# A change to a kernel

A Trainium2 kernel in raw Bass. Each change is traced through the code before it is run; then its result is given, and at the end why.

## The inputs

From the reference program:

~~~python
D_MODEL = 2048
BATCH = 1
SEQ = 1024
DEPTH = 1
CHUNK = 64
EPS = 1e-6
NEG = -1e30
A_HEADS = 16
A_HEAD_DIM = 64
A_WIDTH = A_HEADS * A_HEAD_DIM
A_PREV = 8
REL_CLIP = 128
B_Q_HEADS = 16
B_KV_HEADS = 2
B_GROUP = B_Q_HEADS // B_KV_HEADS
B_HEAD_DIM = 64
B_WIDTH = B_Q_HEADS * B_HEAD_DIM
B_KV_WIDTH = B_KV_HEADS * B_HEAD_DIM
WINDOW = 128
B_PREV = WINDOW // CHUNK - 1
T5_BUCKETS = 32
T5_MAX_DIST = 128
IN_WIDTHS = [A_WIDTH, A_WIDTH, A_WIDTH, A_WIDTH,
             B_WIDTH, B_KV_WIDTH, B_KV_WIDTH, B_WIDTH,
             D_MODEL, D_MODEL]
IN_COLS = sum(IN_WIDTHS)
kernel_name = "hybrid_chunked_relbias_swa_sink_gated_merge"
_drawn_inputs = setup_inputs
def setup_inputs(seed: int = 0) -> dict:
    key = jax.random.key(seed)
    ks = jax.random.split(key, 10)
    f32 = jnp.float32
    return {
        "x": jax.random.normal(ks[0], (BATCH, SEQ, D_MODEL), f32),
        "norm_gain": 1.0 + 0.01 * jax.random.normal(ks[1], (D_MODEL,), f32),
        "w_in": jax.random.normal(ks[2], (D_MODEL, IN_COLS), f32) * D_MODEL ** -0.5,
        "rel_bias_a": 0.1 * jax.random.normal(ks[3], (A_HEADS, 2 * REL_CLIP + 1), f32),
        "t5_bias": 0.1 * jax.random.normal(ks[4], (T5_BUCKETS, B_Q_HEADS), f32),
        "sinks_b": 0.5 * jax.random.normal(ks[5], (B_Q_HEADS,), f32),
        "w_branch_a": jax.random.normal(ks[6], (A_WIDTH, D_MODEL), f32) * A_WIDTH ** -0.5,
        "w_branch_b": jax.random.normal(ks[7], (B_WIDTH, D_MODEL), f32) * B_WIDTH ** -0.5,
        "w_out": jax.random.normal(ks[8], (D_MODEL, D_MODEL), f32) * D_MODEL ** -0.5,
        "final_gain": 1.0 + 0.01 * jax.random.normal(ks[9], (D_MODEL,), f32),
    }
def setup_inputs(seed=0):
    import zlib
    import numpy as np
    out = dict(_drawn_inputs(seed))
    spreads = {}
    factors = {'norm_gain': 8.0, 'rel_bias_a': 8.0, 't5_bias': 8.0, 'sinks_b': 8.0, 'final_gain': 5.57}
    for name, (base, spread) in spreads.items():
        noise = np.random.default_rng([zlib.crc32(name.encode()), seed]).standard_normal(out[name].shape)
        drawn = base * np.exp(spread * noise) if base else spread * noise
        out[name] = __import__('jax').numpy.asarray(drawn.astype(out[name].dtype))
    for name, factor in factors.items():
        out[name] = (out[name] * factor).astype(out[name].dtype)
    return out
~~~

## The kernel

This version passes the check below. Parts that the changes do not touch are left out, as marked.

~~~python
import math
from contextlib import ExitStack
import numpy as np
import concourse.bass as bass
from concourse import mybir
F32 = mybir.dt.float32
F32R = mybir.dt.float32r
ALU = mybir.AluOpType
ACT = mybir.ActivationFunctionType
AX = mybir.AxisListType
P = 128
HALF = 512
NEG = -1e30
EPS = 1e-6
D_MODEL, SEQ, CHUNK = 2048, 1024, 64
HEADS, HEAD_DIM = 16, 64
KV_HEADS = 2
A_PREV, B_PREV = 8, 1
REL_CLIP = 128
T5_BUCKETS, T5_MAX_DIST = 32, 128
WIDTH = HEADS * HEAD_DIM
KV_WIDTH = KV_HEADS * HEAD_DIM
PAIRS = HEADS // 2
KT = D_MODEL // P
QT = SEQ // P
SPAN = A_PREV * CHUNK // P + 1
PIECE = 8
COLS = PIECE * P
EXT = 3 * P
BIAS_ROWS = 2 * P
IN_WIDTHS = [WIDTH, WIDTH, WIDTH, WIDTH, WIDTH, KV_WIDTH, KV_WIDTH, WIDTH, D_MODEL, D_MODEL]
STARTS = [sum(IN_WIDTHS[:i]) // P for i in range(len(IN_WIDTHS))]
QA, KA, VA, ZA, QB, KB, VB, ZB, GA, GB = STARTS
GATES = 2 * D_MODEL // P
A_GATES, B_GATES = 2, 1
A_TILES = 4 + A_GATES
B_TILES = 2 + B_GATES
TAIL_TILES = GATES - PAIRS * (A_GATES + B_GATES)
OUT_BLOCKS = D_MODEL // HALF
A_PIECES = 2 * A_TILES
B_PIECES = 2 * B_TILES
AT_B0 = PAIRS * A_PIECES
AT_B = AT_B0 + 4
AT_TAIL = AT_B + PAIRS * B_PIECES
AT_MERGE = AT_TAIL + 2 * TAIL_TILES
AT_OUT = AT_MERGE + 2 * KT
PIECES = AT_OUT + OUT_BLOCKS * KT // 2
PER_PIECE = PIECE * 2 * 3
BLOCK = KT // 2
GROUP = QT // 2
AT_LAST = PIECES - BLOCK
USES = PIECES + BLOCK
A_LEAD, B_LEAD = 3, 1
A_STEPS, B_STEPS = 2 * QT, QT
A_SLOTS = A_LEAD + A_STEPS + 2
B_SLOTS = B_LEAD + B_STEPS + 2
def in_tile_order():
    order = []
    for p in range(PAIRS):
        order += [VA + p, QA + p, KA + p, ZA + p] + [GA + A_GATES * p + j for j in range(A_GATES)]
    order += [VB, KB]
    for p in range(PAIRS):
        order += [QB + p, ZB + p] + [GA + A_GATES * PAIRS + B_GATES * p + j for j in range(B_GATES)]
    order += [GA + (A_GATES + B_GATES) * PAIRS + j for j in range(TAIL_TILES)]
    return order
def t5_bucket(rel_pos):
    nb = T5_BUCKETS // 2
    ret = (rel_pos > 0).astype(np.int32) * nb
    n = np.abs(rel_pos)
    exact = nb // 2
    large = exact + (np.log(np.maximum(n, 1) / exact) / np.log(T5_MAX_DIST / exact) * (nb - exact)).astype(np.int32)
    return (ret + np.where(n < exact, n, np.minimum(large, nb - 1))).astype(np.int32)
def selections():
    rel = 2 * P - 1 - np.arange(EXT)
    row = np.clip(rel, -REL_CLIP, REL_CLIP) + REL_CLIP - 1
    a = np.zeros((BIAS_ROWS, EXT), np.float32)
    n = np.arange(EXT)
    used = n < EXT - 1
    a[row[used], n[used]] = 1
    a[BIAS_ROWS - 1] -= used
    b = np.zeros((T5_BUCKETS, EXT), np.float32)
    b[t5_bucket(-rel)[used], n[used]] = 1
    return a, b
def masks():
    q = np.arange(P)[:, None] // CHUNK
    k = np.arange(2 * P)[None, :] // CHUNK - 2
    out = []
    for prev in (A_PREV, B_PREV):
        out.append(np.where((k <= q) & (k >= q - prev), 0.0, NEG).astype(np.float32))
    return np.stack(out, 1)
def at(i, per, base):
    return base if i is None else i * per + base
ROUND_TILES = A_TILES
ROUND_PAIRS_B = 2
B0_TILE, B_TILE = AT_B0 // 2, AT_B // 2
TAIL_TILE = AT_TAIL // 2
assert B_TILES * ROUND_PAIRS_B == ROUND_TILES and B0_TILE % 2 == B_TILE % 2 == TAIL_TILE % 2 == 0
def build(nc, x, gain, final_gain, weights, table_a, table_b, sinks, sel_a, sel_b, mask, ident_in, out):
    gates_dram = nc.dram_tensor("gates_dram", (GATES, P, SEQ), F32, kind="Internal").ap()
    gated_dram = nc.dram_tensor("gated_dram", (2 * PAIRS, P, SEQ), F32, kind="Internal").ap()
    bias_dram = nc.dram_tensor("bias_dram", (2, HEADS, P, 2 * P), F32, kind="Internal").ap()
    ext_dram = nc.dram_tensor("ext_dram", (2, HEADS, EXT), F32, kind="Internal").ap()
    with ExitStack() as ctx:
        place = [640]
        def sb(name, shape, dt=F32, where=None):
            size = 4 * math.prod(shape[1:])
            size += -size % 32
            start = place[0] if where is None else where[0]
            if where is None:
                place[0] += size
            else:
                where[0] += size
            return nc.alloc_sbuf_tensor_at(name, shape, dt, offset=start)
        def sem(name):
            return ctx.enter_context(nc.semaphore(name))
# ... lines 116 to 128 left out
        def over(name, shape, dt, tensor_at):
            return nc.alloc_sbuf_tensor_at(name, shape, dt, offset=tensor_at)
# ... lines 131 to 147 left out
        sel_a_sb = over("sel_a_sb", [P, 2, EXT], F32, sig_at)
        table_a_sb = over("table_a_sb", [P, 2, HEADS], F32, masks_at)
# ... lines 150 to 168 left out
        ps = ctx.enter_context(nc.psum_tensor("ps", [P, 8, HALF], F32))
        flat = ps[:, :, :].rearrange("p b n -> p (b n)")
        TURN = 3
        S = flat[:, 3 * HALF:5 * HALF]
        T = flat[:, 5 * HALF:7 * HALF]
        O = flat[:, 7 * HALF:8 * HALF]
# ... lines 175 to 245 left out
        BIASED_A = 2 * QT + 2 * (QT - SPAN + 1)
        def spans(t):
            return min(t + 1, SPAN)
        def raw_wait(eng, i, per, g):
            eng.wait_ge(raw_ready[g % 2], at(i, 8 * per, 16 * (g // 2 + 1)))
        def split_hi(act, i, per, g):
            raw_wait(act, i, per, g)
            if g >= 2 or i is not None:
                act.wait_ge(piece_used, at(i, per, g - 1))
            nc.scalar.activation(w_hi[:, g % 2], raw[:, g % 2], ACT.Copy).then_inc(hi_ready, 1)
        def split_lo(dve, i, per, g):
            dve.wait_ge(hi_ready, at(i, per, g + 1))
            nc.vector.tensor_tensor(w_lo[:, g % 2], raw[:, g % 2], w_hi[:, g % 2].bitcast(F32),
                                    ALU.subtract).then_inc(lo_ready, 1)
        def bank(tile, h):
            return (2 * tile + h) % TURN
        def merge_bank(tile, branch, half):
            return 4 * tile + 2 * (1 - branch) + half
        def project(pe, i, per, g, tile, first, last):
            b = g % 2
            if first >= last:
                return
            for n in range(first, last):
                h, k, m = n // (3 * PIECE), n // 3 % PIECE, n % 3
                if n == 0:
                    pe.wait_ge(lo_ready, at(i, per, g + 1))
                if b == 0 and n % (3 * PIECE) == 0 and (i is not None or 2 * tile + h >= TURN):
                    pe.wait_ge(bank_taken[bank(tile, h)], at(i, per // TURN, (2 * tile + h) // TURN))
                w, a = ((w_hi, act_hi), (w_hi, act_lo), (w_lo, act_hi))[m]
                kt = PIECE * b + k
                mm = nc.tensor.matmul(ps[:, bank(tile, h)], w[:, b, k * P:(k + 1) * P],
                                      a[:, kt, h * HALF:(h + 1) * HALF],
                                      start=(kt == 0 and m == 0), stop=(kt == KT - 1 and m == 2))
                if n == PER_PIECE - 1:
                    mm.then_inc(piece_used, 1)
                elif b and n == 3 * PIECE - 1:
                    mm.then_inc(half_summed, 1)
        def taken(eng, i, tile, h, per=2 * ROUND_TILES):
            eng.wait_ge(bank_taken[bank(tile, h)], at(i, per // TURN, (2 * tile + h) // TURN + 1))
        def half_done(eng, i, tile, h, per=2 * ROUND_TILES):
            if h == 0:
                eng.wait_ge(half_summed, at(i, per // 2, tile + 1))
            else:
                eng.wait_ge(piece_used, at(i, per, 2 * tile + 2))
        def a_step(s):
            t, a = s // 2, s % 2
            return t, a, (SPAN + 1 - spans(t)) * P
        def a_scores(pe, i, n0, s):
# ... lines 294 to 300 left out
            for lo, hi in ((c0, 4 * P), (max(c0, 4 * P), 6 * P)):
# ... lines 302 to 304 left out
                for j, k in enumerate((k_hi2, k_lo2)):
                    mm = nc.tensor.matmul(S[:, lo:hi], q_stack[:, a, t * P:(t + 1) * P],
                                          k[:, a, keys + lo:keys + hi], start=(j == 0), stop=(j == 1))
            mm.then_inc(scores_ready, 1)
        def a_softmax(dve, i, n0, s, b0):
            t, a, c0 = a_step(s)
# ... lines 311 to 322 left out
        def a_exp(act, i, n0, s):
            t, a, c0 = a_step(s)
            act.wait_ge(max_ready, at(i, A_STEPS, n0 + s + 1))
            nc.scalar.activation(probs[:, s % 2, :6 * P - c0], S[:, c0:6 * P], ACT.Exp,
                                 bias=neg_max[:, 2 * a:2 * a + 1],
                                 accum_out=exp_sum[:, 2 * a:2 * a + 1]).then_inc(exp_ready, 1)
        def a_normalise(dve, i, n0, s):
            t, a, c0 = a_step(s)
            inv = exp_inv[:, 2 * a:2 * a + 1]
            dve.wait_ge(exp_ready, at(i, A_STEPS, n0 + s + 1))
            nc.vector.reciprocal(inv, exp_sum[:, 2 * a:2 * a + 1]).then_inc(inv_ready, 1)
            dve.wait_ge(inv_ready, at(i, A_STEPS, n0 + s + 1))
            nc.vector.tensor_scalar(probs[:, s % 2, :6 * P - c0], probs[:, s % 2, :6 * P - c0], inv, None,
                                    ALU.mult).then_inc(probs_ready, 1)
        def a_turn(pe, i, n0, s):
            t, a, c0 = a_step(s)
            pe.wait_ge(probs_ready, at(i, A_STEPS, n0 + s + 1))
            if s == 0:
                pe.wait_ge(v_ready, at(i, 1, 1))
            if i is not None or n0 + s:
                pe.wait_ge(pT_ready, at(i, A_STEPS, n0 + s))
            for j in range(spans(t)):
                tr = nc.tensor.transpose(T[:, j * P:(j + 1) * P], probs[:, s % 2, j * P:(j + 1) * P], ident[:, :])
            tr.then_inc(turned, 1)
        def turned_hi(act, i, per, n, cols):
            act.wait_ge(turned, at(i, per, n + 1))
            if i is not None or n >= 2:
                act.wait_ge(pv_ready, at(i, per, n - 1))
            nc.scalar.activation(pT[:, n % 2, 0, cols], T[:, cols], ACT.Copy).then_inc(pT_hi_ready, 1)
        def turned_lo(dve, i, per, n, cols):
            dve.wait_ge(pT_hi_ready, at(i, per, n + 1))
            nc.vector.tensor_tensor(pT[:, n % 2, 1, cols], T[:, cols], pT[:, n % 2, 0, cols].bitcast(F32),
                                    ALU.subtract).then_inc(pT_ready, 1)
        def a_values(pe, i, n0, s):
            t, a, c0 = a_step(s)
            pe.wait_ge(pT_ready, at(i, A_STEPS, n0 + s + 1))
            if i is not None or n0 + s:
                pe.wait_ge(o_taken, at(i, A_STEPS, n0 + s))
            for j in range(spans(t)):
                mm = nc.tensor.matmul(O[:, :2 * P].rearrange("p (r n) -> p r n", r=2),
                                      v_parts[:, t + 1 - spans(t) + j, a].rearrange("p h d -> p (h d)"),
                                      pT[:, s % 2, :, j * P:(j + 1) * P],
                                      start=(j == 0), stop=(j == spans(t) - 1))
            mm.then_inc(pv_ready, 1)
        def o_half(n):
            return slice(n % 2 * HEAD_DIM, (n % 2 + 1) * HEAD_DIM)
        def o_rest(act, i, per, n, cols):
            act.wait_ge(pv_ready, at(i, per, n + 1))
            if i is not None or n >= 2:
                act.wait_ge(o_added, at(i, per, n - 1))
            nc.scalar.activation(o_sum[o_half(n), :cols], O[HEAD_DIM:, :cols], ACT.Copy).then_inc(rest_ready, 1)
        def o_take(dve, i, per, n, cols):
            dve.wait_ge(rest_ready, at(i, per, n + 1))
            nc.vector.tensor_tensor(o_sum[o_half(n), :cols], O[:HEAD_DIM, :cols], o_sum[o_half(n), :cols], ALU.add)\
                .then_inc(o_taken, 1)
        def oT_add(pool, i, per, n, heads, t, pairs, m):
            pool.wait_ge(o_taken, at(i, per, n + 1))
            if n % (A_STEPS if m == 1 else B_STEPS) == 0 and (i is not None or pairs):
                pool.wait_ge(gated_stored, at(i, 16 * m, 16 * pairs))
            for j, a in enumerate(heads):
                c, low = j * P, (len(heads) + j) * P
                last = nc.gpsimd.tensor_tensor(
                    oT[a * HEAD_DIM:(a + 1) * HEAD_DIM, t * P:(t + 1) * P], o_sum[o_half(n), c:c + P],
                    o_sum[o_half(n), low:low + P], ALU.add)
            last.then_inc(o_added, 1)
        def b_scores(pe, i, n0, s, kv, q_tile):
# ... lines 389 to 395 left out
            for a in range(2):
                for j, k in enumerate((k_hi2, k_lo2)):
                    mm = nc.tensor.matmul(S[:, a * HALF + c0:a * HALF + 2 * P], q_stack[:, a, s * P:(s + 1) * P],
                                          k[:, kv, keys + c0:keys + 2 * P], start=(j == 0), stop=(j == 1))
            mm.then_inc(scores_ready, 1)
        SB = S.rearrange("p (a n) -> p a n", a=2)
        def b_softmax(dve, i, n0, s, pair):
# ... lines 403 to 442 left out
        def b_turn(pe, i, n0, s):
            n = n0 + s
            if s == 0:
                pe.wait_ge(v_ready, PAIRS + 1)
            pe.wait_ge(probs_ready, at(i, 2 * B_STEPS, n + 1))
            pe.wait_ge(pT_ready, at(i, 2 * B_STEPS, n))
            for j in range(0 if s else 1, 2):
                for a in range(2):
                    tr = nc.tensor.transpose(T[:, (2 * j + a) * P:(2 * j + a + 1) * P],
                                             probs[:, n % 2, (2 * a + j) * P:(2 * a + j + 1) * P], ident[:, :])
            tr.then_inc(turned, 1)
        def b_cols(s):
            return slice(0 if s else 2 * P, 4 * P)
        def b_values(pe, i, n0, s, kv):
            n = n0 + s
            pe.wait_ge(pT_ready, at(i, 2 * B_STEPS, n + 1))
            pe.wait_ge(o_taken, at(i, 2 * B_STEPS, n))
            for j in range(0 if s else 1, 2):
                mm = nc.tensor.matmul(O.rearrange("p (r n) -> p r n", r=2),
                                      v_parts[:, s - 1 + j, kv].rearrange("p h d -> p (h d)"),
                                      pT[:, n % 2, :, 2 * j * P:2 * (j + 1) * P],
                                      start=(j == (0 if s else 1)), stop=(j == 1))
            mm.then_inc(pv_ready, 1)
        def q_hi(act, i, tile, h):
            half_done(act, i, tile, h)
            for a in range(2):
                last = nc.scalar.activation(q_stack[0:64, a, h * HALF:(h + 1) * HALF],
                                            ps[a * 64:a * 64 + 64, bank(tile, h)], ACT.Copy,
                                            scale=HEAD_DIM ** -0.5)
            last.then_inc(part_hi, 1)
        def q_lo(dve, i, n, tile, h):
            dve.wait_ge(part_hi, at(i, 4, n))
            for a in range(2):
                last = nc.vector.scalar_tensor_tensor(
                    q_stack[64:128, a, h * HALF:(h + 1) * HALF], ps[a * 64:a * 64 + 64, bank(tile, h)],
                    HEAD_DIM ** -0.5, q_stack[0:64, a, h * HALF:(h + 1) * HALF].bitcast(F32),
                    ALU.mult, ALU.subtract)
            last.then_inc(bank_taken[bank(tile, h)], 1)
        def k_hi(act, i, tile, h):
            half_done(act, i, tile, h)
            for a in range(2):
                last = nc.scalar.activation(k_hi2[0:64, a, h * HALF:(h + 1) * HALF],
                                            ps[a * 64:a * 64 + 64, bank(tile, h)], ACT.Copy)
            last.then_inc(part_hi, 1)
        def k_lo(dve, i, n, tile, h):
            dve.wait_ge(part_hi, at(i, 4, n))
            for a in range(2):
                last = nc.vector.tensor_tensor(
                    k_lo2[0:64, a, h * HALF:(h + 1) * HALF], ps[a * 64:a * 64 + 64, bank(tile, h)],
                    k_hi2[0:64, a, h * HALF:(h + 1) * HALF].bitcast(F32), ALU.subtract)
            last.then_inc(bank_taken[bank(tile, h)], 1)
        def k_double(dve, i, tile):
            for h in range(2):
                taken(dve, i, tile, h)
            for k in (k_hi2, k_lo2):
                last = nc.vector.tensor_copy(k[64:128, :, :], k[0:64, :, :])
            last.then_inc(k_doubled, 1)
        def v_copy(dve, i, tile, h):
            half_done(dve, i, tile, h)
            if i is not None or tile:
                dve.wait_ge(gated_ready, at(i, 1, tile // ROUND_TILES))
            nc.vector.tensor_copy(vT[:, h * HALF:(h + 1) * HALF], ps[:, bank(tile, h)])\
                .then_inc(bank_taken[bank(tile, h)], 1)
        def v_turn(pe, i, tile, pairs):
            for h in range(2):
                taken(pe, i, tile, h)
            if i is not None or pairs:
                pe.wait_ge(pT_ready, at(i, A_STEPS, A_STEPS * pairs))
            for t in range(QT):
                tr = nc.tensor.transpose(T[:, t * P:(t + 1) * P], vT[:, t * P:(t + 1) * P], ident[:, :])
            tr.then_inc(v_turned, 1)
        v_view = v_parts[:, :, :, :, :].rearrange("p t a h d -> p (t a) h d")
        T_view = T.rearrange("p (m d) -> p m d", d=HEAD_DIM)
        def v_hi(act, i, n):
            act.wait_ge(v_turned, at(i, 1, n + 1))
            nc.scalar.activation(v_view[:, :, 0, :], T_view, ACT.Copy).then_inc(v_hi_ready, 1)
        def v_lo(dve, i, n):
            dve.wait_ge(v_hi_ready, at(i, 1, n + 1))
            nc.vector.tensor_tensor(v_view[:, :, 1, :], T_view, v_view[:, :, 0, :].bitcast(F32),
                                    ALU.subtract).then_inc(v_ready, 1)
        def z_take(act, i, tile, h, pairs, m):
            half_done(act, i, tile, h)
            if i is not None or pairs:
                act.wait_ge(gated_ready, at(i, m, pairs))
            nc.scalar.activation(z_raw[:, h * HALF:(h + 1) * HALF], ps[:, bank(tile, h)], ACT.Copy)\
                .then_inc(bank_taken[bank(tile, h)], 1)
        def z_sigmoid(act, i, tile):
            for h in range(2):
                taken(act, i, tile, h)
            nc.scalar.activation(vT[:, :], z_raw[:, :], ACT.Sigmoid).then_inc(z_sig_ready, 1)
        def gate_take(act, i, tile, h, gates, m, per=2 * ROUND_TILES):
            half_done(act, i, tile, h, per)
            if i is not None or gates:
                act.wait_ge(gate_stored[h], at(i, 16 * m, 16 * gates))
            nc.scalar.activation(sig[:, h], ps[:, bank(tile, h)], ACT.Copy)\
                .then_inc(bank_taken[bank(tile, h)], 1)
        def gate_store(act, i, tile, gate, per_gate, h):
            taken(act, i, tile, h)
            act.dma_start(gates_dram[at(i, per_gate, gate), :, h * HALF:(h + 1) * HALF], sig[:, h])\
                .then_inc(gate_stored[h], 16)
        def gate_pair(pool, i, pairs, m, z_tile, n):
            for h in range(2):
                taken(pool, i, z_tile, h)
            pool.wait_ge(o_added, at(i, A_STEPS, n))
            nc.gpsimd.tensor_tensor(oT[:, :], oT[:, :], z_raw[:, :], ALU.mult).then_inc(z_applied, 1)
            pool.wait_ge(z_applied, at(i, m, pairs + 1))
            pool.wait_ge(z_sig_ready, at(i, m, pairs + 1))
            nc.gpsimd.tensor_tensor(oT[:, :], oT[:, :], vT[:, :], ALU.mult).then_inc(gated_ready, 1)
        def pair_store(sp, i, m, pairs):
            sp.wait_ge(gated_ready, at(i, m, pairs + 1))
            sp.dma_start(gated_dram[at(i, m, pairs)], oT[:, :]).then_inc(gated_stored, 16)
        def mask_bias(pool, i, mixer, loads, per, n):
            pool.wait_ge(bias_ready, at(i, per, loads))
            for a in range(2):
                last = nc.gpsimd.tensor_tensor(bias[:, a], bias[:, a], masks_sb[:, mixer], ALU.add)
            last.then_inc(bias_masked, 1)
        def slot_tasks(slots, tiles):
            total = tiles * 2 * PER_PIECE
            def after(products):
                return next(s for s in range(slots + 1) if s * total // slots >= products)
            splits = {after(c * PER_PIECE): c for c in range(2 * tiles)}
            takes = {after((4 * m + 3 + h) * PER_PIECE // 2): (m, h) for m in range(tiles) for h in range(2)}
            assert len(splits) == 2 * tiles and len(takes) == 2 * tiles
            return splits, takes
        A_LATE, B_LATE = 1 + A_GATES, 1 + B_GATES
        A_SPLITS, A_TAKES = slot_tasks(A_SLOTS, A_LATE)
        B_SPLITS, B_TAKES = slot_tasks(B_SLOTS, B_LATE)
        A_FIRST, B_FIRST = A_PIECES - 2 * A_LATE, B_PIECES - 2 * B_LATE
        PER = 2 * ROUND_TILES
        GATES_BEFORE_B = PAIRS * A_GATES
        B_ROUNDS = PAIRS // KV_HEADS // ROUND_PAIRS_B
        A_DONE = PAIRS * A_STEPS
        def slot_share(pe, i, slot, slots, tiles, g0):
            total = tiles * 2 * PER_PIECE
            first, last = slot * total // slots, (slot + 1) * total // slots
            for c in range(2 * tiles):
                project(pe, i, PER, g0 + c, (g0 + c) // 2, max(first - c * PER_PIECE, 0),
                        min(last - c * PER_PIECE, PER_PIECE))
        def b_rounds():
            for kv in range(KV_HEADS):
                yield kv, kv * (PAIRS // KV_HEADS)
        block = ctx.enter_context(nc.Block())
        @block.sync
        def _(sp):
            def load_x(t):
                sp.dma_start(x_sb[:, t, :], x[0, t * P:(t + 1) * P, :]).then_inc(x_ready[t], 16)
            def load(i, per, g):
                if g >= 2:
                    sp.wait_ge(lo_ready, at(i, per, g - 1))
                piece = at(i, per, g if g < PIECES else g - BLOCK)
                sp.dma_start(raw[:, g % 2], weights[piece]).then_inc(raw_ready[g % 2], 16)
            load_x(0)
            sp.dma_start(ident[:, :], ident_in).then_inc(ident_ready, 16)
            sp.dma_start(gain_sb[:, :], gain).then_inc(gain_ready, 16)
            for t in range(1, 4):
                load_x(t)
            load(None, 0, 0)
            load_x(4)
            load_x(5)
            load(None, 0, 1)
            load_x(6)
            load_x(7)
            sp.dma_start(table_a_sb[:, :, :], table_a).then_inc(tables_ready, 16)
            sp.dma_start(sel_a_sb[:, :, :], sel_a).then_inc(tables_ready, 16)
            sp.dma_start(table_b_sb[:, :], table_b).then_inc(tables_ready, 16)
            sp.dma_start(sel_b_sb[:, :], sel_b).then_inc(tables_ready, 16)
            def windows(c):
# ... lines 610 to 613 left out
                if c == 3:
                    sp.wait_ge(ext_stored, 16)
                    for mixer in range(2):
                        rows = bass.AP(ext_dram.tensor, mixer * HEADS * EXT + P - 1,
                                       [[EXT, HEADS], [-1, P], [1, 2 * P]])
                        sp.dma_start(bias_dram[mixer], rows).then_inc(windows_stored, 16)
                if c == 4:
                    sp.wait_ge(windows_stored, 32)
            def a_round(i):
                for c in range(A_PIECES):
                    if i is None:
                        windows(c)
                    if c == (4 if i is None else 2):
# ... lines 627 to 631 left out
                        sp.dma_start(bias[:, :, :], bias_dram[0, heads].rearrange("h p n -> p h n"))\
                            .then_inc(bias_ready, 16)
                    load(i, PER, 2 + c)
            a_round(None)
            with sp.Fori(1, PAIRS) as i:
                a_round(i)
            for c in range(4):
                load(None, 0, AT_B0 + 2 + c)
            for kv, before in b_rounds():
                with sp.Fori(0, B_ROUNDS) as i:
                    for u in range(ROUND_PAIRS_B):
# ... lines 643 to 650 left out
                        for c in range(B_PIECES):
                            load(i, PER, AT_B + pair * B_PIECES + 2 + c)
            pair_store(sp, None, 0, 2 * PAIRS - 1)
            for c in range(2 * TAIL_TILES):
                load(None, 0, AT_TAIL + 2 + c)
                if c % 2 and c < 8:
                    sp.wait_ge(gated_stored, 16 * 2 * PAIRS)
                    k = 4 * (c // 2)
                    sp.dma_start(mixed[:, k:k + 4], gated_dram[k:k + 4].rearrange("k p n -> p k n"))\
                        .then_inc(gated_loaded[c // 2], 16)
            def load_gates(i, m):
                for b in range(2):
                    load(i, 4, AT_MERGE + 2 + 2 * m + b)
                for h in range(2):
                    n = 2 * m + h
                    if i is not None or n:
                        sp.wait_ge(mixed_ready, at(i, 4, n))
                    for branch in range(2):
                        sp.dma_start(sig[:, branch],
                                     gates_dram[at(i, 2, branch * KT + m), :, h * HALF:(h + 1) * HALF])\
                            .then_inc(gates_loaded, 16)
            for b in range(2):
                sp.wait_ge(gate_stored[b], 16 * GATES)
            for m in range(2):
                load_gates(None, m)
            with sp.Fori(1, KT // 2) as i:
                for m in range(2):
                    load_gates(i, m)
            for c in range(KT // 2):
                load(None, 0, AT_OUT + 2 + c)
                if c == 3:
                    sp.wait_ge(conv_ready, 2 * KT)
                    for b in range(OUT_BLOCKS):
                        sp.dma_start(y[:, :, b * HALF:(b + 1) * HALF],
                                     x[0].rearrange("(t p) n -> p t n", p=P)[:, :, b * HALF:(b + 1) * HALF])\
                            .then_inc(residual_loaded, 16)
                if c == 4:
                    sp.dma_start(final_gain_sb[:, :], final_gain[0:HALF].partition_broadcast(P))\
                        .then_inc(final_gain_loaded, 16)
            with sp.Fori(1, OUT_BLOCKS - 1) as i:
                for c in range(KT // 2):
                    load(i, KT // 2, AT_OUT + 2 + c)
                    if c == 4:
                        sp.wait_ge(gain_applied, i * QT)
                        sp.dma_start(final_gain_sb[:, :],
                                     final_gain[bass.ds(i * HALF, HALF)].partition_broadcast(P))\
                            .then_inc(final_gain_loaded, 16)
            def store(t):
                for scaled in (y_scaled_act, y_scaled_pool, y_scaled_dve):
                    sp.wait_ge(scaled, t + 1)
                sp.dma_start(out[0, t * P:(t + 1) * P, :], y[:, t, :]).then_inc(out_stored, 16)
            for c in range(2, 2 * BLOCK):
                load(None, 0, AT_LAST + c)
                if c == 4:
                    sp.wait_ge(gain_applied, (OUT_BLOCKS - 1) * QT)
                    sp.dma_start(final_gain_sb[:, :], final_gain[D_MODEL - HALF:].partition_broadcast(P))\
                        .then_inc(final_gain_loaded, 16)
                if c >= 2 * BLOCK - GROUP:
                    store(c - (2 * BLOCK - GROUP))
            for t in range(GROUP, QT):
                store(t)
            sp.wait_ge(out_stored, 16 * QT)
        @block.tensor
        def _(pe):
            pe.wait_ge(ident_ready, 16)
            for half in range(2):
                for t in range(4):
                    pe.wait_ge(x_scaled, 4 * half + t + 1)
                for k in range(KT + 3):
                    n = half * KT + k
                    if k < KT:
                        if n >= 4:
                            pe.wait_ge(h_ready, n - 3)
                        for t in range(4):
                            tr = nc.tensor.transpose(ps[:, 3 + n % 4, t * P:(t + 1) * P],
                                                     x_sb[:, 4 * half + t, k * P:(k + 1) * P], ident[:, :])
                        tr.then_inc(x_turned, 1)
                    if k >= 3:
                        first = 3 * PIECE * half + (k - 3) % PIECE * 3
                        pe.wait_ge(h_ready, n - 2)
                        project(pe, None, 0, (k - 3) // PIECE, 0, first, first + 3)
            pe.wait_ge(tables_ready, 16 * 4)
            for r in range(2):
                mm = nc.tensor.matmul(ps[:HEADS, 3, :EXT], table_a_sb[:, r], sel_a_sb[:, r], start=(r == 0), stop=(r == 1))
            mm.then_inc(ext_made, 1)
            nc.tensor.matmul(ps[:HEADS, 4, :EXT], table_b_sb[:, :], sel_b_sb[:, :], start=True, stop=True)\
                .then_inc(ext_made, 1)
            def a_round(i):
                for c in range(0 if i is not None else 2, A_FIRST):
                    if c == 3:
                        v_turn(pe, i, 0, 0)
                    if c == 3 and i is None:
                        pe.wait_ge(ext_copied, 2)
                    project(pe, i, PER, c, c // 2, 0, PER_PIECE)
                for slot in range(A_SLOTS):
                    s = slot - A_LEAD
                    if 0 <= s < A_STEPS:
                        a_scores(pe, i, 0, s)
                    if 1 <= s <= A_STEPS:
                        a_turn(pe, i, 0, s - 1)
                    if 2 <= s <= A_STEPS + 1:
                        a_values(pe, i, 0, s - 2)
                    slot_share(pe, i, slot, A_SLOTS, A_LATE, A_FIRST)
            a_round(None)
            with pe.Fori(1, PAIRS) as i:
# ... lines 756 to 783 left out
            def merge_piece(i, c):
# ... lines 785 to 792 left out
                for k in range(PIECE):
                    if i is None and tile == 0:
                        pe.wait_ge(conv_ready, PIECE * branch + k + 1)
                    for m, (w, a, half) in enumerate(((w_hi, act_hi, 0), (w_hi, act_lo, 0), (w_hi, act_hi, 1),
                                                      (w_hi, act_lo, 1), (w_lo, act_hi, 0), (w_lo, act_hi, 1))):
                        mm = nc.tensor.matmul(ps[:, merge_bank(tile, branch, half)], w[:, g % 2, k * P:(k + 1) * P],
                                              a[:, PIECE * branch + k, half * HALF:(half + 1) * HALF],
                                              start=(k == 0 and m in (0, 2)), stop=(k == PIECE - 1 and m >= 4))
                mm.then_inc(piece_used, 1)
            for c in range(4):
                merge_piece(None, c)
            with pe.Fori(1, KT // 2) as i:
                for c in range(4):
                    merge_piece(i, c)
            def out_products(g, c, t):
                for kk in range(2):
                    k = 2 * c + kk
                    for m, (a, w) in enumerate(((act_hi, w_hi), (act_hi, w_lo), (act_lo, w_hi))):
                        mm = nc.tensor.matmul(ps[:, t], a[:, k, t * P:(t + 1) * P],
                                              w[:, g % 2, kk * HALF:(kk + 1) * HALF],
                                              start=(k == 0 and m == 0), stop=(k == KT - 1 and m == 2))
                return mm
            def out_block(i):
                order = [(c, t) for c in range(KT // 2) for t in range(QT)]
                if i is None:
                    order[:2 * QT] = [(c, 4 * high + t) for high in range(2) for c in range(2) for t in range(4)]
                for c, t in order:
                    g = AT_OUT + c
                    if t in (0, 4):
                        pe.wait_ge(lo_ready, at(i, BLOCK, g + 1))
                        if i is None:
                            pe.wait_ge(conv_ready, KT + 2 * c + 2)
                    if c == 0 and i is None:
                        pe.wait_ge(b_scaled, 2 * KT - (2 if t < 4 else 0))
                    elif c == 0:
                        pe.wait_ge(block_ready, at(i, QT, t + 1 - QT))
                    mm = out_products(g, c, t)
                    if t == QT - 1:
                        mm.then_inc(piece_used, 1)
                    elif c == BLOCK - 1:
                        mm.then_inc(bank_summed, 1)
            out_block(None)
            with pe.Fori(1, OUT_BLOCKS - 1) as i:
                out_block(i)
            for group in range(2):
                tokens = range(group * GROUP, (group + 1) * GROUP)
                order = [(c, t) for c in range(BLOCK) for t in tokens]
                if group:
                    order[-2 * GROUP:] = [(c, t) for t in tokens for c in (BLOCK - 2, BLOCK - 1)]
                for c, t in order:
                    g = AT_LAST + group * BLOCK + c
                    if t == tokens[0]:
                        pe.wait_ge(lo_ready, g + 1)
                    if c == 0:
                        pe.wait_ge(block_ready, QT * (OUT_BLOCKS - 2) + t + 1)
                    mm = out_products(g, c, t)
                    if t == tokens[-1]:
                        mm.then_inc(piece_used, 1)
                    elif c == BLOCK - 1:
                        mm.then_inc(bank_summed, 1)
        @block.scalar
        def _(act):
            act.wait_ge(eps_ready, 1)
            def square(t):
                act.wait_ge(x_ready[t], 16)
                nc.scalar.activation(squares_out, x_sb[:, t, :].rearrange("p (k n) -> p k n", k=4), ACT.Square,
                                     accum_out=sumsq[:, t:t + 1]).then_inc(squared, 1)
                act.wait_ge(squared, t + 1)
                nc.scalar.activation(rms[:, t:t + 1], sumsq[:, t:t + 1], ACT.Sqrt, bias=eps[:, :],
                                     scale=1.0 / D_MODEL).then_inc(rooted, 1)
            for t in range(4):
                square(t)
            act.wait_ge(gain_ready, 16)
            for n in range(2 * KT):
                half, k = divmod(n, KT)
                if n == 2:
                    split_hi(act, None, 0, 0)
                if n == 8:
                    split_hi(act, None, 0, 1)
                if half == 0 and k % 4 == 3:
                    square(4 + k // 4)
                act.wait_ge(x_turned, n + 1)
                nc.scalar.activation(act_hi[:, k, half * HALF:(half + 1) * HALF], ps[:, 3 + n % 4], ACT.Copy,
                                     scale=gain_sb[:, k:k + 1]).then_inc(h_hi_ready, 1)
            def a_round(i):
                for c in range(A_FIRST):
                    if i is not None or c:
                        split_hi(act, i, PER, c + 1)
                    if c == 3:
                        v_hi(act, i, 0)
                        q_hi(act, i, 1, 0)
                    if c == 4:
                        q_hi(act, i, 1, 1)
                    if c == 5:
                        k_hi(act, i, 2, 0)
                for slot in range(A_SLOTS + 2):
                    s = slot - A_LEAD
                    if 1 <= s <= A_STEPS:
                        turned_hi(act, i, A_STEPS, s - 1, slice(0, spans((s - 1) // 2) * P))
# ... lines 892 to 947 left out
            def tail_take(n):
                gate_take(act, None, TAIL_TILE + n // 2, n % 2, GATES - TAIL_TILES + n // 2, 0)
            def tail_store(n):
                gate_store(act, None, TAIL_TILE + n // 2, GATES - TAIL_TILES + n // 2, 0, n % 2)
# ... lines 952 to 958 left out
            def convert_hi(k):
                act.wait_ge(gated_loaded[k // 4], 16)
                nc.scalar.activation(act_hi[:, k], mixed[:, k], ACT.Copy).then_inc(conv_hi, 1)
            def gates_sigmoid(i, n):
                act.wait_ge(gates_loaded, at(i, 4 * 32, 32 * (n + 1)))
                nc.scalar.activation(sig[:, :, :], sig[:, :, :], ACT.Sigmoid).then_inc(gates_ready, 1)
# ... lines 965 to 983 left out
            def squares(b, t):
                n = QT * b + t
                if n >= 2:
                    act.wait_ge(y_squared, n - 1)
                act.wait_ge(block_ready, n + 1)
                nc.scalar.activation(sig[:, t % 2], y[:, t, b * HALF:(b + 1) * HALF], ACT.Square,
                                     accum_out=y_parts[:, n:n + 1]).then_inc(y_squared, 1)
            def root(t):
                act.wait_ge(y_summed, t + 1)
                nc.scalar.activation(rms[:, t:t + 1], y_stats[:, t:t + 1], ACT.Sqrt, bias=eps[:, :],
                                     scale=1.0 / D_MODEL).then_inc(y_rooted, 1)
            def scale(t):
                if t == 0:
                    act.wait_ge(gain_applied, (OUT_BLOCKS - 1) * QT)
                act.wait_ge(y_inv, t + 1)
                part_of = y[:, t, :2 * HALF]
                nc.scalar.activation(part_of, part_of, ACT.Copy, scale=rms[:, t:t + 1]).then_inc(y_scaled_act, 1)
            def convert_mixed_hi(k):
                act.wait_ge(mixed_ready, 2 * (k + 1))
                nc.scalar.activation(act_hi[:, k], mixed[:, k], ACT.Copy).then_inc(conv_hi, 1)
            act.wait_ge(piece_used, AT_OUT - 1)
            for k in range(KT // 2):
                convert_mixed_hi(k)
            for c in range(BLOCK):
                split_hi(act, None, 0, AT_OUT + c + 1)
                if c == 0:
                    gates_sigmoid(None, 2 * KT - 1)
                    act.wait_ge(piece_used, AT_OUT)
                    for k in range(KT // 2, KT):
                        convert_mixed_hi(k)
            for b in range(1, OUT_BLOCKS):
                for c in range(BLOCK):
                    split_hi(act, None, 0, AT_OUT + b * BLOCK + c + 1)
                    if c == 0:
                        for t in range(QT):
                            squares(b - 1, t)
            for t in range(GROUP):
                squares(OUT_BLOCKS - 1, t)
            for c in range(BLOCK - 1):
                split_hi(act, None, 0, PIECES + c + 1)
                if c < GROUP:
                    root(c)
                if 1 <= c <= GROUP:
                    scale(c - 1)
            for t in range(GROUP, QT + 2):
                if t < QT:
                    squares(OUT_BLOCKS - 1, t)
                if GROUP < t <= QT:
                    root(t - 1)
                if t >= GROUP + 2:
                    scale(t - 2)
        @block.vector
        def _(dve):
            nc.vector.memset(eps[:, :], EPS).then_inc(eps_ready, 1)
            def scale_x(t):
                dve.wait_ge(rooted, t + 1)
                nc.vector.reciprocal(rms[:, t:t + 1], rms[:, t:t + 1]).then_inc(rms_ready, 1)
                dve.wait_ge(rms_ready, t + 1)
                nc.vector.tensor_scalar(x_sb[:, t, :], x_sb[:, t, :], rms[:, t:t + 1], None, ALU.mult)\
                    .then_inc(x_scaled, 1)
            for t in range(4):
                scale_x(t)
            for n in range(2 * KT):
                half, k = divmod(n, KT)
                if n == 3:
                    split_lo(dve, None, 0, 0)
                if n == 9:
                    split_lo(dve, None, 0, 1)
                if half == 0 and k % 4 == 3:
                    scale_x(4 + k // 4)
                dve.wait_ge(h_hi_ready, n + 1)
                part_of = slice(half * HALF, (half + 1) * HALF)
                nc.vector.scalar_tensor_tensor(act_lo[:, k, part_of], ps[:, 3 + n % 4], gain_sb[:, k:k + 1],
                                               act_hi[:, k, part_of].bitcast(F32), ALU.mult, ALU.subtract)\
                    .then_inc(h_ready, 1)
            def a_round(i):
                for c in range(A_FIRST):
                    if i is not None or c:
                        split_lo(dve, i, PER, c + 1)
                    if c in (1, 2):
                        v_copy(dve, i, 0, c - 1)
                    if c == 2 and i is None:
                        for m in range(2):
                            dve.wait_ge(ext_made, m + 1)
                            nc.vector.tensor_copy(ext_sb[:, m], ps[:HEADS, 3 + m, :EXT]).then_inc(ext_copied, 1)
                    if c == 3:
                        v_lo(dve, i, 0)
                        q_lo(dve, i, 1, 1, 0)
# ... lines 1072 to 1125 left out
            def convert_lo(k, n):
                dve.wait_ge(conv_hi, n + 1)
                nc.vector.tensor_tensor(act_lo[:, k], mixed[:, k], act_hi[:, k].bitcast(F32), ALU.subtract)\
                    .then_inc(conv_ready, 1)
            def merge_take(i, m, tile):
                for h in range(2):
                    n = 2 * m + h
                    part_of = slice(h * HALF, (h + 1) * HALF)
                    mixed_tile = mixed[:, at(i, 2, m)]
                    dve.wait_ge(piece_used, at(i, 4, AT_MERGE + 2 * m + 2))
                    dve.wait_ge(gates_ready, at(i, 4, n + 1))
                    nc.vector.tensor_tensor(mixed_tile[:, part_of], ps[:, merge_bank(tile, 0, h)], sig[:, 0], ALU.mult)\
                        .then_inc(a_scaled, 1)
                    nc.vector.tensor_tensor(sig[:, 1], ps[:, merge_bank(tile, 1, h)], sig[:, 1], ALU.mult)\
                        .then_inc(b_scaled, 1)
            for c in range(2 * TAIL_TILES):
# ... lines 1142 to 1159 left out
            for k in range(KT // 2):
                convert_lo(k, KT + k)
            split_lo(dve, None, 0, AT_OUT + 1)
            merge_take(None, KT - 1, 1)
            for k in range(KT // 2, KT):
                convert_lo(k, KT + k)
            def add(i, b, t):
                first = at(i, HALF, b * HALF)
                part_of = y[:, t, bass.ds(first, HALF)]
                nc.vector.tensor_tensor(part_of, part_of, ps[:, t], ALU.add).then_inc(block_ready, 1)
            def add_block(i, b):
                for t in range(QT):
                    if t < QT - 1:
                        dve.wait_ge(bank_summed, at(i, QT - 1, (QT - 1) * b + t + 1))
                    else:
                        dve.wait_ge(piece_used, at(i, BLOCK, AT_OUT + (b + 1) * BLOCK))
                    add(i, b, t)
            def total(t):
                dve.wait_ge(y_squared, QT * (OUT_BLOCKS - 1) + t + 1)
                nc.vector.tensor_reduce(y_stats[:, t:t + 1], y_parts[:, t::QT], axis=AX.X, op=ALU.add)\
                    .then_inc(y_summed, 1)
            def finish(t):
                dve.wait_ge(y_rooted, t + 1)
                nc.vector.reciprocal(rms[:, t:t + 1], rms[:, t:t + 1]).then_inc(y_inv, 1)
                dve.wait_ge(y_inv, t + 1)
                if t == 0:
                    dve.wait_ge(final_gain_loaded, 16 * OUT_BLOCKS)
                dve.wait_ge(block_ready, QT * (OUT_BLOCKS - 1) + t + 1)
                part_of = y[:, t, D_MODEL - HALF:]
                nc.vector.scalar_tensor_tensor(part_of, part_of, rms[:, t:t + 1], final_gain_sb[:, :],
                                               ALU.mult, ALU.mult).then_inc(y_scaled_dve, 1)
            for c in range(1, BLOCK):
                split_lo(dve, None, 0, AT_OUT + c + 1)
            dve.wait_ge(residual_loaded, 16 * OUT_BLOCKS)
            add_block(None, 0)
            with dve.Fori(1, OUT_BLOCKS - 1) as i:
                for c in range(BLOCK):
                    split_lo(dve, i, BLOCK, AT_OUT + c + 1)
                add_block(i, 0)
            for c in range(BLOCK):
                split_lo(dve, None, 0, AT_LAST + c + 1)
            for t in range(GROUP):
# ... lines 1202 to 1205 left out
                add(None, OUT_BLOCKS - 1, t)
            for c in range(BLOCK - 1):
                split_lo(dve, None, 0, PIECES + c + 1)
                if c < GROUP:
# ... lines 1210 to 1226 left out
            def a_round(i):
                mask_bias(pool, i, 0, 16, 16, 0)
                for s in range(A_STEPS):
                    oT_add(pool, i, A_STEPS, s, (s % 2,), s // 2, 0, 1)
                gate_pair(pool, i, 0, 1, 3, A_STEPS)
# ... lines 1232 to 1244 left out
            def merge_add(i, m):
                for h in range(2):
                    part_of = mixed[:, at(i, 2, m)][:, h * HALF:(h + 1) * HALF]
                    pool.wait_ge(b_scaled, at(i, 4, 2 * m + h + 1))
                    nc.gpsimd.tensor_tensor(part_of, part_of, sig[:, 1], ALU.add).then_inc(mixed_ready, 1)
# ... lines 1250 to 1265 left out
def kernel(**inputs):
# ... lines 1267 to 1279 left out
    arrays = {
# ... lines 1281 to 1283 left out
        "weights": weights,
        "table_a": a["rel_bias_a"][:, 1:].T.reshape(2, P, HEADS).transpose(1, 0, 2),
        "table_b": a["t5_bias"],
        "sinks": a["sinks_b"],
# ... lines 1288 to 1294 left out
    args = [nc.dram_tensor(k, v.shape, F32, kind="ExternalInput").ap() for k, v in arrays.items()]
    out = nc.dram_tensor("out", (1, SEQ, D_MODEL), F32, kind="ExternalOutput").ap()
# ... lines 1297 to 1300 left out
~~~

## The check

Each version is built for the chip and then run in the instruction-level simulator with its race detector on. The run must end, and the outputs must be finite and agree with the reference within bounds. A version can fail by a data race, a semaphore race, a deadlock, NaN or inf, wrong values, a read of memory that it has not written, or a refusal by the build. The simulator fills memory that was never written with NaN and refuses most reads of bytes that still belong to an earlier tile.

## Change 1, to the kernel above

~~~diff
--- before.py
+++ after.py
@@ -865,9 +865,9 @@
             act.wait_ge(gain_ready, 16)
             for n in range(2 * KT):
                 half, k = divmod(n, KT)
-                if n == 2:
+                if n == 5:
                     split_hi(act, None, 0, 0)
-                if n == 8:
+                if n == 12:
                     split_hi(act, None, 0, 1)
                 if half == 0 and k % 4 == 3:
                     square(4 + k // 4)
@@ -1045,9 +1045,9 @@
                 scale_x(t)
             for n in range(2 * KT):
                 half, k = divmod(n, KT)
-                if n == 3:
+                if n == 6:
                     split_lo(dve, None, 0, 0)
-                if n == 9:
+                if n == 13:
                     split_lo(dve, None, 0, 1)
                 if half == 0 and k % 4 == 3:
                     scale_x(4 + k // 4)
~~~

### Trace

1. The diff, hunk by hunk.
   - ACT startup loop: `split_hi(act, None, 0, 0)` moves from `n == 2` to `n == 5`, and `split_hi(act, None, 0, 1)` from `n == 8` to `n == 12`. Touched: `raw`, `w_hi[:, 0]`, `w_hi[:, 1]`, `raw_ready`, `hi_ready`.
   - DVE startup loop: `split_lo(dve, None, 0, 0)` moves from `n == 3` to `n == 6`, and `split_lo(dve, None, 0, 1)` from `n == 9` to `n == 13`. Touched: `raw`, `w_hi`, `w_lo`, `hi_ready`, `lo_ready`.
   - No shape, bank, tensor or operand changes.

2. ACT's order, first hunk. Each trip runs any split, then any `square`, then `act.wait_ge(x_turned, n + 1)`, then the activation that increments `h_hi_ready`. A split placed at `n == 5` therefore follows the waits of trips 0 to 4, the last being `x_turned >= 5`. The split at `n == 12` follows the wait `x_turned >= 12`.

3. What supplies `x_turned`? On PE, with half 0, each k first transposes if `k < KT` and ends with `tr.then_inc(x_turned, 1)`. From k = 3 it then runs `pe.wait_ge(h_ready, n - 2)` and `project(...)`.
   - k = 0, 1, 2: transposes into banks 3, 4, 5; `x_turned` = 3. No projection.
   - k = 3: `n >= 4` is false, so there is no wait; transposes into bank 6; `x_turned` = 4. Then `h_ready >= 1`, then `project(pe, None, 0, 0, 0, 0, 3)`.

4. Does that projection wait for the moved split? In `project`, `n == 0` runs `pe.wait_ge(lo_ready, at(i, per, g + 1))`. With `i` None and g = 0, this is `lo_ready >= 1`. `first` is `3 * PIECE * half + (k - 3) % PIECE * 3` = 0, so `n == 0` is included. PE stands here until `split_lo` of piece 0 completes. The next transposes (k = 4), which would raise `x_turned` to 5, come later in PE's program.

5. Can the split still happen? `split_lo` of piece 0 waits `hi_ready >= 1`. The only first increment of `hi_ready` is `split_hi` of piece 0, now at ACT's n = 5. ACT reaches it only past n = 4, which waits `x_turned >= 5`. `x_turned` stands at 4. The cycle is: PE at `lo_ready >= 1`, DVE's `split_lo` behind `hi_ready >= 1`, ACT at `x_turned >= 5`, PE again. DVE itself stops at n = 4 on `h_hi_ready >= 5`, before reaching its own `n == 6`.

6. Could another increment release it? `x_turned` is incremented only by those transposes in the printed lines. `hi_ready` and `lo_ready` at this stage come only from `split_hi` and `split_lo`. ACT's `square(4)` at n = 3 waits `x_ready[4]` and its own `squared`; DVE's `scale_x(4)` at n = 3 waits `rooted >= 5`. SP loads these without any wait on PE, since `load(None, 0, 0)` and `load(None, 0, 1)` skip `lo_ready`. They complete but raise none of the needed semaphores.

7. How did the old placement fit? ACT at n = 2 needs only `x_turned >= 2` beforehand, and DVE at n = 3 needs `h_hi_ready >= 3`, which needs `x_turned >= 3`. PE offers 4 before it stops. The new placement needs 5 for ACT and 6 for DVE's loop position.

8. Piece 1, for completeness. PE at k = 11 has `x_turned` = 12 and calls `project` with g = 1 and first 0, which waits `lo_ready >= 2`. ACT's split at n = 12 needs only `x_turned >= 12`, so that one alone would be reachable. DVE's at `n == 13` follows trip 12's `h_hi_ready >= 13`, hence `x_turned >= 13`. That comes from k = 12, behind PE's wait. This is a second cycle, even if the first were absent.

9. Memory hazards before the stall: the executed prefix contains transposes into banks 3 to 6, each read behind `x_turned` by ACT and behind `h_hi_ready` by DVE. The k = 4 transpose that would reuse bank 3 never issues, and no matmul has read `w_hi` or `w_lo`. ACT and DVE touch one bank in turn through `h_hi_ready`. The prefix has no unordered pair created by the change. Operands are unchanged, so no engine or memory rule is newly touched.

10. Weighing: the cycle in step 5 depends only on program order and semaphore counts, so it holds on every schedule and comes first. The cycle of step 8 lies behind it. The left-out parts of the later rounds are never reached. The forecast is a stall in the startup loop, with PE waiting at `lo_ready >= 1` and ACT at `x_turned >= 5`.

Verdict before the run: it deadlocks (chance of passing: 1 in 100).

### Result

The version deadlocked.

~~~text
DeadlockException: Deadlock detected!
simulate(): machine quiescent with 64 timeline(s) still parked — deadlock:
  core 0 I-100: parked on SemWait { wait: SyncWait { sync_type: semaphore, id: 127, ant_name: Some("lo_ready"), wait_mode: sem_ge_imm, wait_value: Some(1), wait_reg: None }, receive_overhead_ns: 0 }
  core 0 I-11330: parked on SemWait { wait: SyncWait { sync_type: semaphore, id: 111, ant_name: Some("masks_ready"), wait_mode: sem_ge_imm, wait_value: Some(16), wait_reg: None }, receive_overhead_ns: 8 }
  core 0 I-7264: parked on SemWait { wait: SyncWait { sync_type: semaphore, id: 117, ant_name: Some("x_turned"), wait_mode: sem_ge_imm, wait_value: Some(5), wait_reg: None }, receive_overhead_ns: 8 }
[cut]
~~~

## Trying a fix

Steps 5 and 8 found both cycles. I-100 is SP's `lo_ready` wait for 1, in its `load` of piece 2; I-7264 is ACT's `x_turned` wait for 5. Both splits of piece 0 must be reachable with 4 transposes, and those of piece 1 with 12; trips 4 and 12 are the latest such.

~~~diff
--- before.py
+++ after.py
@@ -866,5 +866,5 @@
             for n in range(2 * KT):
                 half, k = divmod(n, KT)
-                if n == 5:
+                if n == 4:
                     split_hi(act, None, 0, 0)
                 if n == 12:
@@ -1046,7 +1046,7 @@
             for n in range(2 * KT):
                 half, k = divmod(n, KT)
-                if n == 6:
+                if n == 4:
                     split_lo(dve, None, 0, 0)
-                if n == 13:
+                if n == 12:
                     split_lo(dve, None, 0, 1)
                 if half == 0 and k % 4 == 3:
~~~

ACT and DVE reach trip 4 with `x_turned` at 4 and trip 12 with it at 12, the counts PE supplies before its `lo_ready` waits. ACT's split at `n == 12` stays. Every split is later than in the original. Increment order on each engine, the `hi_ready` pairing and the `raw` reuse guard are unchanged. The remaining risk is a left-out overlay such as `squares_out`, which is small. Chance of passing: 95 in 100.

The patched version passed the check.

The run confirms that neither cycle remains with both pieces' splits at trips 4 and 12; it was not run on a chip. The patch cures the fault without an added wait. The increment order that the try calls unchanged is so only within each semaphore: those of `hi_ready` and `lo_ready` now fall at other places among those of `h_hi_ready` and `h_ready`. It gives up one trip of ACT's delay for piece 0, two of DVE's for piece 0 and one of DVE's for piece 1. No hunk was tested alone. The forecast's remark on `squares_out` guessed at left-out lines; the passing run shows no such fault.

## Why change 1 failed

A split has to be reachable with the transposes that PE issues before it waits for that split. The rule comes from the code's waits and program order. Before the change, the splits of piece 0 and piece 1 stood early enough in both loops. The Trainium skill's hang page names an unsatisfiable set of semaphore waits as a cause of hangs, so a chip would hang too (not run).

The trace in hindsight. The forecast was right, and by the real cause. Steps 3 to 5 decided it, and they hold.

The second cycle in step 8 recounts correctly. No run shows it by itself, since the first cycle stops the program before it. The patched version lacks it: ACT's split at `n == 12` follows `x_turned >= 12`, and DVE's, now at `n == 12` too, follows `h_hi_ready >= 12`, both within the 12 that PE has supplied. No deciding step rested on left-out lines.

To carry over. When a producer is moved later in a loop that several engines step through together, count the tokens the peer has issued before it blocks on that producer, and compare with the tokens needed to reach the new place on each engine in the chain.
